# A change to a kernel

A Trainium2 kernel in Tile. Each change is traced through the code before it is run; then its result is given, and at the end why.

## The inputs

From the reference program:

~~~python
D_MODEL = 1024
BATCH = 1
SEQ = 512
DEPTH = 2
HEAD_DIM = 64
N_HEADS = D_MODEL // HEAD_DIM
N_HEADS_A = N_HEADS // 4
N_HEADS_B = N_HEADS // 4
N_HEADS_C = N_HEADS - N_HEADS_A - N_HEADS_B
WIDTH_A = N_HEADS_A * HEAD_DIM
WIDTH_B = N_HEADS_B * HEAD_DIM
WIDTH_C = N_HEADS_C * HEAD_DIM
DIFF_DIM = HEAD_DIM // 2
ROPE_THETA = 500000.0
ROPE_FRACTION = 4
Q_BLOCK = 128
MOBA_BLOCK = 256
MOBA_TOPK = 3
MOBA_Q_CHUNK = 32
DILATED_PATTERNS = ((128, 1), (512, 4), (2048, 16))
SW_BLOCK = 128
D_FF = ((8 * D_MODEL // 3 + 255) // 256) * 256
CONV_WIDTH = 3
EPS = 1e-6
NEG_INF = -1e30
kernel_name = 'hybrid_diff_moba_dilated_block'
_drawn_inputs = setup_inputs
def setup_inputs(seed: int = 0) -> dict:
    key = jax.random.key(seed)
    ks = jax.random.split(key, 16)
    nrm = jax.random.normal
    return {
        'x': nrm(ks[0], (BATCH, SEQ, D_MODEL), jnp.float32),
        'positions': jnp.broadcast_to(jnp.arange(SEQ, dtype=jnp.int32)[None, :], (BATCH, SEQ)),
        'g_mix': 1.0 + 0.02 * nrm(ks[1], (DEPTH, D_MODEL), jnp.float32),
        'w_in': nrm(ks[2], (DEPTH, D_MODEL, 3 * D_MODEL), jnp.float32) * D_MODEL ** -0.5,
        'w_out': nrm(ks[3], (DEPTH, D_MODEL, D_MODEL), jnp.float32) * D_MODEL ** -0.5,
        'lambda_q1': 0.1 * nrm(ks[4], (DEPTH, DIFF_DIM), jnp.float32),
        'lambda_k1': 0.1 * nrm(ks[5], (DEPTH, DIFF_DIM), jnp.float32),
        'lambda_q2': 0.1 * nrm(ks[6], (DEPTH, DIFF_DIM), jnp.float32),
        'lambda_k2': 0.1 * nrm(ks[7], (DEPTH, DIFF_DIM), jnp.float32),
        'g_diff': 1.0 + 0.02 * nrm(ks[8], (DEPTH, HEAD_DIM), jnp.float32),
        'g_ffn': 1.0 + 0.02 * nrm(ks[9], (DEPTH, D_MODEL), jnp.float32),
        'w_up': nrm(ks[10], (DEPTH, D_MODEL, 2 * D_FF), jnp.float32) * D_MODEL ** -0.5,
        'conv_w': nrm(ks[11], (DEPTH, CONV_WIDTH, 2 * D_FF), jnp.float32) * CONV_WIDTH ** -0.5,
        'conv_b': 0.01 * nrm(ks[12], (DEPTH, 2 * D_FF), jnp.float32),
        'w_down': nrm(ks[13], (DEPTH, D_FF, D_MODEL), jnp.float32) * D_FF ** -0.5,
        'g_final': 1.0 + 0.02 * nrm(ks[14], (D_MODEL,), jnp.float32),
    }
def setup_inputs(seed=0):
    import zlib
    import numpy as np
    out = dict(_drawn_inputs(seed))
    spreads = {}
    factors = {'g_mix': 2.684,
     'lambda_q2': 6.561,
     'g_diff': 4.505,
     'g_ffn': 2.777,
     'conv_b': 5.673,
     'g_final': 2.871}
    for name, (base, spread) in spreads.items():
        noise = np.random.default_rng([zlib.crc32(name.encode()), seed]).standard_normal(out[name].shape)
        drawn = base * np.exp(spread * noise) if base else spread * noise
        out[name] = __import__('jax').numpy.asarray(drawn.astype(out[name].dtype))
    for name, factor in factors.items():
        out[name] = (out[name] * factor).astype(out[name].dtype)
    return out
~~~

## The kernel

This version passes the check below. Parts that the changes do not touch are left out, as marked.

~~~python
import math
from collections import deque
from contextlib import ExitStack
import numpy as np
import concourse.bass as bass
import concourse.tile as tile
from concourse import mybir
from concourse._compat import with_exitstack
F = mybir.dt.float32
FR = mybir.dt.float32r
I32 = mybir.dt.int32
AF = mybir.ActivationFunctionType
OP = mybir.AluOpType
S, D, DEPTH, DFF = 512, 1024, 2, 2816
NT = S // 128
KD = D // 128
NF = DFF // 128
EPS = 1e-6
THETA = 500000.0
NEG = -1e30
SC64 = 64.0 ** -0.5
SC32 = 32.0 ** -0.5
MAGIC = 1.5 * 2.0 ** 23
PI_IN = 3.1415925
RAW_BUFS, HL_BUFS, PAGES, NORM_PAGES, QUADS, SIDE_BANKS, WIDE = 5, 4, 16, 7, 10, 4, 3
FOLDS = [(0, 6), (6, 6), (12, 6)]
PLAIN = (18, 4)
PRIO = 300
FOLD_UNITS = [("w1", 0), ("w1", 1), ("w2", 0), ("w2", 1), ("w1", 2), ("w2", 2),
              ("w3", 0), ("w4", 0), ("w3", 1), ("w4", 1), ("w3", 2), ("w4", 2)]
def _two_pi_parts():
    c1 = 6.25
    c2 = 34.0 / 1024.0
    rest = 2.0 * math.pi - c1 - c2
    e = math.floor(math.log2(abs(rest)))
    c3 = round(rest * 2.0 ** (4 - e)) * 2.0 ** (e - 4)
    return c1, c2, c3, rest - c3
def _inv_freq(rot):
    half = rot // 2
    j = np.arange(half, dtype=np.float32) * np.float32(2.0) / np.float32(rot)
    return np.power(np.float32(THETA), -j).astype(np.float32)
def _rope_consts():
    c = np.zeros((128, 4), np.float32)
    inv = _inv_freq(16)
    for p in range(128):
        r = p % 64
        if r < 16:
            c[p] = (inv[r % 8], -1.0 if r < 8 else 1.0, 1.0, 0.0)
        else:
            c[p] = (0.0, 1.0, 0.0, 1.0)
    return c
@with_exitstack
def kernel_body(
    ctx: ExitStack,
    tc: tile.TileContext,
    x: bass.AP,
    positions: bass.AP,
    g_mix: bass.AP,
    w_in: bass.AP,
    w_out: bass.AP,
    lambda_q1: bass.AP,
    lambda_k1: bass.AP,
    lambda_q2: bass.AP,
    lambda_k2: bass.AP,
    g_diff: bass.AP,
    g_ffn: bass.AP,
    w_up: bass.AP,
    conv_w: bass.AP,
    conv_b: bass.AP,
    w_down: bass.AP,
    g_final: bass.AP,
    rope_c: bass.AP,
    out: bass.AP,
):
    nc = tc.nc
    in_order = [False]
    class Ordered:
        def __init__(self, engine):
            self.engine = engine
        def __getattr__(self, name):
            f = getattr(self.engine, name)
            def call(*a, **k):
                i = f(*a, **k)
                if in_order[0]:
                    tc.keep_in_program_order(i)
                return i
            return call
    V, A, G, T = Ordered(nc.vector), Ordered(nc.scalar), Ordered(nc.gpsimd), Ordered(nc.tensor)
    const = ctx.enter_context(tc.tile_pool(name="const", bufs=1))
    sb = ctx.enter_context(tc.tile_pool(name="sb", bufs=1))
    pp = ctx.enter_context(tc.tile_pool(name="pp", bufs=1, space=bass.MemoryType.PSUM))
    NORM = {"gbc", "hn", "o", "ya", "ra", "sh", "yf"}
    def page(name, dtype=F, shape=(128, 512)):
        norm = name in NORM
        return sb.tile(list(shape), dtype, name=name, tag="pg" if norm else "ap",
                       bufs=NORM_PAGES if norm else PAGES)
    def quad(name, dtype=FR):
        return sb.tile([128, 4, 512], dtype, name=name, tag="quad", bufs=QUADS)
    SIDE = {"gb", "sc", "ptp", "pv", "ov", "stk", "htp", "cvp", "upv", "dz", "dw"}
    def bank(name, dtype=F, shape=(128, 512)):
        side = name in SIDE
        return pp.tile(list(shape), dtype, name=name, tag="side" if side else "main",
                       bufs=SIDE_BANKS if side else 8 - SIDE_BANKS)
    def stat(name, n=8):
        return sb.tile([128, 8], F, name=name, tag="stat", bufs=24)[:, :n]
    tables = {"load": None, "ops": []}
    def behind(ins, prev):
        tc.add_manual_dep(ins.ins, prev.ins.name,
                          mybir.DependencyInfo(mybir.DependencyClass.NoSync, mybir.DependencyReason.DATA),
                          reason="one table set at a time")
    def table_set(name):
        p = A.preload_act_table_set(name)
        for i in tables["ops"]:
            behind(p, i)
        if tables["load"] is not None:
            behind(p, tables["load"])
        tables.update(load=p, ops=[])
    def act(out, in_, func, **kw):
        i = A.activation(out, in_, func, **kw)
        behind(i, tables["load"])
        tables["ops"].append(i)
    LN_EXP = "natural_log_exp_and_others"
    SILU = "silu_and_others"
    units = []
    def add_tok(w, l, rows, pieces):
        for r in rows:
            units.append(("t", w, l, r, pieces))
    def add_feat(w, l, c0):
        units.append(("f", w, l, c0, None))
    KTILES = [(0, 2), (2, 2), (4, 2), (6, 2)]
    PLAIN_ROWS = [(PLAIN[0] + k, 2) for k in range(0, PLAIN[1], 2)]
    def add_up(l, f0, n):
        for f in range(f0, f0 + n):
            add_feat(w_up, l, 128 * f)
            add_feat(w_up, l, DFF + 128 * f)
    for l in range(DEPTH):
        add_tok(w_in, l, KTILES, [(0, 512)])
        add_tok(w_in, l, KTILES, [(512, 256), (1280, 256)])
        add_tok(w_in, l, KTILES, [(2560, 512)])
        for p in range(2):
            add_feat(w_in, l, 768 + 128 * p)
            add_feat(w_in, l, 1024 + 128 * p)
        for p in range(4):
# ... lines 144 to 160 left out
    RAWS = {"t": 1, "f": 1, "w1": 1, "w2": 0, "w3": 1, "w4": 0}
    def raw_tile(shape=(128, 2, 512)):
        return sb.tile(list(shape), F, name="raw", tag="raw", bufs=RAW_BUFS)
    def emit_dma(force=False):
        u = n_dma[0]
        if u >= len(units) or (not force and n_raw[0] + RAWS[units[u][0]] > RAW_BUFS):
            return False
        n_dma[0] += 1
        kind, w, l, a, pieces = units[u]
# ... lines 170 to 190 left out
        raws[u] = raw
        return True
    adding = deque()
    def quarters(l, a):
        return w_down[l, a * 128:(a + 2) * 128, :].rearrange("(k p) (c n) -> p k c n", k=2, c=2)
    def add_now(dst, src):
        tc.keep_in_program_order(nc.gpsimd.dma_start(out=dst, in_=src, accum_op=OP.add))
    def add_loaded():
        while adding:
            add_now(*adding.popleft())
    def sum_steps(l, a):
        b = quarters(l, a)
        tt = sb.tile([128, 2, 512], F, name="tt", tag="qkst", bufs=WIDE)
        kept[l, a] = tt
        tc.keep_in_program_order(nc.sync.dma_start(out=tt, in_=b[:, 0]))
        return [lambda: add_now(tt, b[:, :, 1]), lambda: add_now(tt[:, 0], b[:, 1, 1])]
    def hi_lo(src, shape=(128, 2, 512), n=None):
        hi = sb.tile(list(shape), FR, name="whi", tag="whi", bufs=HL_BUFS)
        lo = sb.tile(list(shape), FR, name="wlo", tag="wlo", bufs=HL_BUFS)
        n = n or shape[1]
        A.copy(hi[:, 0:n], src)
        V.tensor_tensor(out=lo[:, 0:n], in0=src, in1=hi[:, 0:n], op=OP.subtract)
        return hi, lo
    def emit_split():
        u = n_split[0]
        if u >= len(units):
            return
        while n_dma[0] <= u:
            emit_dma(True)
        n_split[0] += 1
        raw = raws.pop(u)
        kind, _, l, a, _ = units[u]
        with tc.high_priority(PRIO if u > 3 else 0):
            if kind == "t":
                split[u] = hi_lo(raw[:, 0:a[1]], n=a[1])
                n_raw[0] -= 1
            elif kind == "f":
                split[u] = hi_lo(raw, (128, KD, 128))
                n_raw[0] -= 1
            elif kind in ("w1", "w3"):
                split[u] = hi_lo(raw)
                n_raw[0] -= 1
            elif kind == "w2":
                tt = kept[l, a]
                split[u] = hi_lo(tt)
                add_now(tt[:, 0], quarters(l, a)[:, 1, 0])
            else:
                split[u] = hi_lo(kept.pop((l, a))[:, 0:1], n=1)
        while emit_dma():
            pass
    def use(n=1, ahead=2):
        u0 = n_used[0]
        n_used[0] += n
        while n_split[0] < min(u0 + max(n, 1 + ahead), len(units)):
            emit_split()
        return [split.pop(u) for u in range(u0, u0 + n)]
    now, credit, ratio = [0.0], [0.0], [0.0]
    queues = {k: deque() for k in "EFVTS"}
    class Step:
        __slots__ = ("cost", "fn", "deps", "done")
        def __init__(self, cost, fn, deps=()):
            self.cost, self.fn, self.deps, self.done = cost, fn, deps, None
        def ready(self, force):
            for s, lat in self.deps:
                if s.done is None or (not force and now[0] < s.done + lat):
                    return False
            return True
    def push(kind, cost, fn, deps=()):
        s = Step(cost, fn, tuple(deps))
        queues[kind].append(s)
        return s
    def run_one(force=False):
        for f in ([False, True] if force else [False]):
            for q in queues.values():
                if q and q[0].ready(f):
                    s = q.popleft()
                    s.fn()
                    now[0] += s.cost
                    credit[0] -= s.cost
                    s.done = now[0]
                    return True
        return False
    def tick(us):
        now[0] += us
        credit[0] = min(credit[0] + us * ratio[0], 2.0)
        while credit[0] > 0 and run_one():
            pass
    def drain(step):
        while step.done is None:
            assert run_one(True)
    X = [[const.tile([128, 512], F, name=f"x{t}_{c}") for c in range(2)] for t in range(NT)]
    def load_x(t):
        for c in range(2):
            nc.sync.dma_start(out=X[t][c], in_=x[0, t * 128:(t + 1) * 128, c * 512:(c + 1) * 512])
    gbc = {}
    def load_g(key, src):
        g = [page("gbc") for _ in range(2)]
        for c in range(2):
            s = src[c * 512:(c + 1) * 512]
            nc.sync.dma_start(out=g[c], in_=bass.AP(tensor=s.tensor, offset=s.offset, ap=[[0, 128], [1, 512]]))
        gbc[key] = g
    g_row = [page("g_row", F, (1, 512)) for _ in range(2)]
    for c in range(2):
        nc.scalar.dma_start(out=g_row[c], in_=g_mix[0:1, 512 * c:512 * c + 512])
    load_x(0)
    emit_dma()
    for t in range(1, NT):
        load_x(t)
        if t < 3:
            emit_dma()
    c_pos_t = const.tile([128, NT], I32, name="c_pos_t")
    nc.sync.dma_start(out=c_pos_t, in_=positions[0].rearrange("(t p) -> p t", p=128))
    in_order[0] = True
    jp = const.tile([128, 128], I32, name="jp")
    G.iota(jp, pattern=[[1, 128]], base=0, channel_multiplier=-1)
    ident = const.tile([128, 128], F, name="ident")
    V.tensor_scalar(out=ident, in0=jp, scalar1=0.0, scalar2=None, op0=OP.is_equal)
    identr = const.tile([128, 128], FR, name="identr")
    V.tensor_copy(identr, ident)
    ones = const.tile([1, 128], F, name="ones")
    V.memset(ones, 1.0)
    eps_t = const.tile([128, 1], F, name="eps_t")
    V.memset(eps_t, EPS)
    halfpi = const.tile([128, 1], F, name="halfpi")
    V.memset(halfpi, math.pi / 2)
    m_causal = const.tile([128, 512], F, name="m_causal")
    m_dilated = const.tile([128, 512], F, name="m_dilated")
    dist = page("dist", I32)
    G.iota(dist, pattern=[[-1, 512]], base=384, channel_multiplier=1)
    d_mask, c_mask, w_mask = page("d", I32), page("c"), page("w")
    def mask_steps():
        d, c, w = d_mask, c_mask, w_mask
        ts, tt = V.tensor_scalar, V.tensor_tensor
        def count(m):
            ts(out=d, in0=dist, scalar1=m, scalar2=None, op0=OP.bitwise_and)
            ts(out=w, in0=d, scalar1=0.0, scalar2=None, op0=OP.is_equal)
            tt(out=c, in0=c, in1=w, op=OP.add)
        def bias(n):
            ts(out=w, in0=c, scalar1=float(n), scalar2=math.log(n) / SC64, op0=OP.is_equal, op1=OP.mult)
            tt(out=m_dilated, in0=m_dilated, in1=w, op=OP.add)
        def clear():
            ts(out=w, in0=dist, scalar1=0.0, scalar2=None, op0=OP.is_ge)
            tt(out=c, in0=c, in1=w, op=OP.mult)
            ts(out=m_dilated, in0=c, scalar1=0.0, scalar2=NEG, op0=OP.is_equal, op1=OP.mult)
# ... lines 335 to 346 left out
    ropec = const.tile([128, 4], F, name="ropec")
    nc.sync.dma_start(out=ropec, in_=rope_c)
    lam_in = const.tile([128, 4, DEPTH * 32], F, name="lam_in")
    for i, s in enumerate((lambda_q1, lambda_k1, lambda_q2, lambda_k2)):
        nc.sync.dma_start(out=lam_in[:, i, :],
                            in_=bass.AP(tensor=s.tensor, offset=s.offset, ap=[[0, 128], [1, DEPTH * 32]]))
    gd = const.tile([128, DEPTH], F, name="gd")
    for l in range(DEPTH):
# ... lines 355 to 357 left out
    CP = _two_pi_parts()
    def sincos(ang, k, r, sin, cos, sign):
        V.tensor_scalar(out=k, in0=ang, scalar1=1.0 / (2.0 * math.pi), scalar2=MAGIC, op0=OP.mult, op1=OP.add)
        V.tensor_scalar(out=k, in0=k, scalar1=MAGIC, scalar2=None, op0=OP.subtract)
        src = ang
        for c in CP:
            V.scalar_tensor_tensor(out=r, in0=k, scalar=-c, in1=src, op0=OP.mult, op1=OP.add)
            src = r
        V.tensor_scalar(out=r, in0=r, scalar1=PI_IN, scalar2=-PI_IN, op0=OP.min, op1=OP.max)
        act(sin, r, AF.Sin, scale=sign)
        V.scalar_tensor_tensor(out=k, in0=r, scalar=-1.0, in1=r, op0=OP.mult, op1=OP.max)
        act(cos, k, AF.Sin, scale=-1.0, bias=halfpi)
    cc_t = const.tile([128, NT, 8], F, name="cc_t")
    sn_t = const.tile([128, NT, 8], F, name="sn_t")
    def rope_tokens():
        inv = _inv_freq(8)
        pos = stat("pos_t", NT)
        V.tensor_copy(pos, c_pos_t)
        ang = const.tile([128, NT, 4], F, name="ang_t")
        k = const.tile([128, NT, 4], F, name="k_t")
        r = const.tile([128, NT, 4], F, name="r_t")
        for j in range(4):
            V.tensor_scalar(out=ang[:, :, j], in0=pos, scalar1=float(inv[j]), scalar2=None, op0=OP.mult)
        sincos(ang, k, r, sn_t[:, :, 4:8], cc_t[:, :, 0:4], 1.0)
        V.tensor_copy(cc_t[:, :, 4:8], cc_t[:, :, 0:4])
        V.tensor_scalar(out=sn_t[:, :, 0:4], in0=sn_t[:, :, 4:8], scalar1=-1.0, scalar2=None, op0=OP.mult)
    def over_rows(row):
        b = bank("gb")
        T.matmul(b, lhsT=ones, rhs=row, start=True, stop=True)
        return b
    cos_f = const.tile([128, 512], F, name="cos_f")
    sin_f = const.tile([128, 512], F, name="sin_f")
    def rope_features():
        pi, pf = page("pos_i", I32, (1, 512)), page("pos_f", F, (1, 512))
        nc.gpsimd.dma_start(out=pi, in_=positions[0:1, :])
        ang, k, r = page("ang"), page("k"), page("r")
        V.tensor_copy(pf, pi)
        V.tensor_scalar(out=ang, in0=over_rows(pf), scalar1=ropec[:, 0:1], scalar2=None, op0=OP.mult)
        sincos(ang, k, r, sin_f, cos_f, ropec[:, 1:2])
        V.tensor_scalar(out=sin_f, in0=sin_f, scalar1=ropec[:, 2:3], scalar2=None, op0=OP.mult)
        V.tensor_scalar(out=cos_f, in0=cos_f, scalar1=ropec[:, 2:3], scalar2=ropec[:, 3:4],
                        op0=OP.mult, op1=OP.add)
    nlam = const.tile([128, DEPTH], F, name="nlam")
# ... lines 401 to 416 left out
    bones = const.tile([128, 128], F, name="bones")
    V.memset(bones, 0.0)
    for h in range(2):
        V.memset(bones[64 * h:64 * h + 64, 64 * h:64 * h + 64], 1.0 / 64.0)
    in_order[0] = False
    convs = {}
    def load_conv(l):
        n = 2 * NF
        r1, r2 = (page("cvr", F, (128, 128)) for _ in range(2))
        cw = conv_w[l].rearrange("w (f p) -> (w f) p", p=128)
        cb = conv_b[l].rearrange("(f p) -> f p", p=128)
        nc.gpsimd.dma_start(out=r1, in_=cw[0:128, :])
        nc.gpsimd.dma_start(out=r2[0:3 * n - 128, :], in_=cw[128:3 * n, :])
        nc.gpsimd.dma_start(out=r2[3 * n - 128:4 * n - 128, :], in_=cb)
        convs[l] = (r1, r2)
    def make_conv(l):
        r1, r2 = convs[l]
        m = 8 * NF - 128
        b = bank("cvp")
        T.transpose(b[:, 0:128], r1, ident)
        T.transpose(b[:, 128:128 + m], r2[0:m, :], ident[0:m, 0:m])
        t = sb.tile([128, 8 * NF], F, name="conv", tag="conv", bufs=1)
        A.copy(t, b[:, 0:8 * NF])
        convs[l] = t
    ssum, hn, begun = {}, {}, set()
    def add_squares(t, scr, src, more):
        if t not in ssum:
            ssum[t] = stat("ss")
        st = ssum[t]
        j = 4 if more else 5
        A.activation(scr, src, AF.Square, accum_out=st[:, j:j + 1])
        if more:
            V.tensor_scalar(out=st[:, 0:1], in0=st[:, 4:5], scalar1=1.0 / D, scalar2=EPS if t not in begun else st[:, 0:1],
                            op0=OP.mult, op1=OP.add)
            V.tensor_scalar(out=st[:, 1:2], in0=st[:, 0:1], scalar1=-0.5, scalar2=None, op0=OP.mult)
            begun.add(t)
    def square(t, c, key):
        h = page("hn")
        hn.setdefault(t, []).append(h)
        add_squares(t, h, X[t][c], c == 0)
        if key is not None:
            G.tensor_tensor(out=h, in0=X[t][c], in1=gbc[key][c], op=OP.mult)
    def rstd_of(t):
        st = ssum.pop(t)
        begun.discard(t)
        y, s = st[:, 2:3], st[:, 5:6]
        act(y, s, AF.Ln, scale=1.0 / D, bias=st[:, 0:1])
        V.tensor_scalar(out=st[:, 1:2], in0=s, scalar1=-0.5 / D, scalar2=st[:, 1:2], op0=OP.mult, op1=OP.add)
        act(y, y, AF.Exp, scale=-0.5)
        V.tensor_scalar(out=st[:, 3:4], in0=y, scalar1=y, scalar2=st[:, 1:2], op0=OP.mult, op1=OP.mult)
        V.tensor_scalar(out=st[:, 3:4], in0=st[:, 3:4], scalar1=1.5, scalar2=y, op0=OP.add, op1=OP.mult)
        return st[:, 3:4]
    def norm(t, g=None):
        r = rstd_of(t)
        for c in range(2):
            if g is None:
                V.tensor_scalar(out=hn[t][c], in0=hn[t][c], scalar1=r, scalar2=None, op0=OP.mult)
            else:
                V.scalar_tensor_tensor(out=hn[t][c], in0=X[t][c], scalar=r, in1=g[c], op0=OP.mult, op1=OP.mult)
    hT = {}
    def new_hT():
        hT["hi"] = [quad("hTh") for _ in range(2)]
        hT["lo"] = [quad("hTl") for _ in range(2)]
    def hT_of(t):
        h = hn.pop(t)
        for c in range(2):
            b = bank("htp", F, (128, 4, 128))
            for k in range(4):
                T.transpose(b[:, k, :], h[c][:, 128 * k:128 * k + 128], ident)
            hi = hT["hi"][c][:, :, 128 * t:128 * t + 128]
            lo = hT["lo"][c][:, :, 128 * t:128 * t + 128]
            A.copy(hi, b)
            V.tensor_tensor(out=lo, in0=b, in1=hi, op=OP.subtract)
        now[0] += 0.9
    def three(o, ah, al, bh, bl, first, last):
        T.matmul(o, lhsT=ah, rhs=bh, start=first, stop=False)
        T.matmul(o, lhsT=ah, rhs=bl, start=False, stop=False)
        T.matmul(o, lhsT=al, rhs=bh, start=False, stop=last)
    def tok_mm(o, act, t, wts, ks, first, last):
        n = sum(len(k) for k in ks)
        i = 0
        for (wh, wl), kk in zip(wts, ks):
            for j, k in enumerate(kk):
                ah, al = act(k)
                sl = slice(128 * t, 128 * t + 128)
                three(o, ah[:, sl], al[:, sl], wh[:, j, :], wl[:, j, :], first and i == 0, last and i == n - 1)
                i += 1
        return n * 0.65
    def act_h(k):
        return hT["hi"][k // 4][:, k % 4, :], hT["lo"][k // 4][:, k % 4, :]
    def tok_group(name, evac, joint_first=False, hooks=None):
        banks = [bank(name) for _ in range(NT)]
        if joint_first:
            wts = use(4, 0)
            for t in range(NT):
                if hooks:
                    hooks(t)
                us = 0.0
                for i in range(4):
                    us += tok_mm(banks[t], act_h, t, wts[i:i + 1], [(2 * i, 2 * i + 1)], i == 0, i == 3)
                    if t == NT - 1 and i < 3:
                        emit_split()
                evac(t, banks[t])
                tick(us)
            return
        for i in range(4):
            wts = use()
            for t in range(NT):
                us = tok_mm(banks[t], act_h, t, wts, [(2 * i, 2 * i + 1)], i == 0, i == 3)
                if i == 3:
                    evac(t, banks[t])
                tick(us)
    def feat_group(name):
        b = bank(name)
        (wh, wl), = use()
        for k in range(KD):
            ah, al = act_h(k)
            three_f(b, wh[:, k, :], wl[:, k, :], ah, al, k == 0, k == KD - 1)
            if k % 2:
                tick(1.3)
        return b
    def three_f(o, wh, wl, ah, al, first, last):
        T.matmul(o, lhsT=wh, rhs=ah, start=first, stop=False)
        T.matmul(o, lhsT=wh, rhs=al, start=False, stop=False)
        T.matmul(o, lhsT=wl, rhs=ah, start=False, stop=last)
    def add_x(t, c, b):
        V.tensor_tensor(out=X[t][c], in0=b, in1=X[t][c], op=OP.add)
    att = {}
    def start_attention(l):
        att.clear()
        att.update(l=l, fin={}, order=[])
    def qk_rope_tokens(t, b):
        if t == 0:
            att["sq"] = [quad("sq") for _ in range(2)]
            att["sk"] = [quad("sk") for _ in range(2)]
        y, r = page("ya"), page("ra", F, (128, 16, 8))
        A.copy(y, b)
        yv = y.rearrange("p (g d) -> p g d", d=32)
        cc = cc_t[:, t, None, :].to_broadcast([128, 16, 8])
        V.tensor_tensor(out=r[:, :, 0:4], in0=yv[:, :, 4:8], in1=sn_t[:, t, None, 0:4].to_broadcast([128, 16, 4]),
                        op=OP.mult)
        V.tensor_tensor(out=r[:, :, 4:8], in0=yv[:, :, 0:4], in1=sn_t[:, t, None, 4:8].to_broadcast([128, 16, 4]),
                        op=OP.mult)
        V.tensor_tensor(out=yv[:, :, 0:8], in0=yv[:, :, 0:8], in1=cc, op=OP.mult)
        V.tensor_tensor(out=yv[:, :, 0:8], in0=yv[:, :, 0:8], in1=r, op=OP.add)
        tiles = []
        for qk in range(2):
            w = sb.tile([128, 8, 128], FR, name="qkst", tag="qkst", bufs=WIDE)
            src = y[:, 256 * qk:256 * qk + 256].rearrange("p (m d) -> p m d", d=32)[:, :, None, :].to_broadcast([128, 8, 2, 32])
            if qk == 0:
                wv = w.rearrange("p m (u s d) -> p m s u d", u=2, s=2)
            else:
                wv = w.rearrange("p m (s u d) -> p m s u d", u=2, s=2)
            hi, lo = wv[:, :, 0], wv[:, :, 1]
            A.copy(hi, src)
            V.tensor_tensor(out=lo, in0=src, in1=hi, op=OP.subtract)
            tiles.append(w)
        def stack():
            for qk in range(2):
                for pr in range(2):
                    p = bank("stk", FR, (128, 4, 128))
                    for m in range(4):
                        T.transpose(p[:, m, :], tiles[qk][:, 4 * pr + m, :], identr)
                    dst = att["sk" if qk else "sq"][pr][:, :, 128 * t:128 * t + 128]
                    (A.copy if pr else V.tensor_copy)(dst, p)
        return stack
    def rope_feature(b, name):
        sh, y = page("sh"), page("yf")
        V.stream_shuffle(out=sh, in_=b, mask=[(i + 8) % 16 if i < 16 else i for i in range(32)])
        V.tensor_tensor(out=y, in0=b, in1=cos_f, op=OP.mult)
        V.tensor_tensor(out=sh, in0=sh, in1=sin_f, op=OP.mult)
        V.tensor_tensor(out=y, in0=y, in1=sh, op=OP.add)
        hi = [page(name + "h", FR) for _ in range(2)]
        lo = hi if name == "q" else [page("kl", FR) for _ in range(2)]
        for h in range(2):
            own, other = slice(64 * h, 64 * h + 64), slice(64 - 64 * h, 128 - 64 * h)
            A.copy(hi[h][own], y[own])
            V.tensor_tensor(out=lo[h][other if name == "q" else own], in0=y[own], in1=hi[h][own], op=OP.subtract)
            if name == "k":
                A.copy(hi[h][other], y[own])
                A.copy(lo[h][other], lo[h][own])
        return hi, lo
    def softmax(ps, dst, i, mask, sc, acc):
        n = 128 * (i + 1)
        V.tensor_tensor_reduce(out=dst, in0=ps, in1=mask[:, 512 - n:512], op0=OP.add, op1=OP.min,
                               scale=-sc, scalar=3e38, accum_out=acc[0])
        act(dst, dst, AF.Exp, scale=-1.0, bias=acc[0], accum_out=acc[1])
    def p_views(x3, x20, x1):
        return {3: x3, 2: x20[:, 0:384], 0: x20[:, 384:512], 1: x1}
    def add_pair(kind, pr, mixq, slot, vsrc, qk=None, mask=None, vdep=()):
        st = {}
        l = att["l"]
        order = att["order"]
        def score(h, i):
            n = 128 * (i + 1)
            m = max(n, 256)
            if i == 3:
                if h == 0:
                    st["p"], st["x1"] = {}, page("p1")
                st["p"][h] = p_views(page("p3"), page("p20"), st["x1"][:, 256 * h:256 * h + 256])
            q, k, kl = qk[0][0][h], qk[1][0][h], qk[1][1][h]
            sl = slice(128 * i, 128 * i + 128)
            b, p, s = bank("sc"), st["p"][h][i], stat("sm", 3)
            T.matmul(b[:, 0:m], lhsT=q[:, sl], rhs=k[:, 0:m], start=True, stop=False)
            T.matmul(b[:, 0:m], lhsT=q[:, sl], rhs=kl[:, 0:m], start=False, stop=True)
            softmax(b[:, 0:n], p, i, mask, SC64, (s[:, 0:1], s[:, 1:2]))
            V.reciprocal(s[:, 2:3], s[:, 1:2])
            G.tensor_scalar(out=p, in0=p, scalar1=s[:, 2:3], scalar2=1.0, op0=OP.mult, op1=OP.mult)
        def score_diff(h, i):
            n = 128 * (i + 1)
            m = max(n, 256)
            if i == 3:
# ... lines 629 to 631 left out
                st["p"][h] = st["e"][0]
            sq, sk = att["sq"][pr], att["sk"][pr]
            s = stat("sm")
            bs = [bank("sc") for _ in range(2)]
            for c in range(2):
                T.matmul(bs[c][:, 0:m], lhsT=sq[:, 2 * h + c, 128 * i:128 * i + 128], rhs=sk[:, 2 * h + c, 0:m],
                         start=True, stop=True)
            for c in range(2):
                softmax(bs[c][:, 0:n], st["e"][c][i], i, m_causal, SC32, (s[:, c:c + 1], s[:, 2 + c:3 + c]))
# ... lines 641 to 643 left out
            V.scalar_tensor_tensor(out=e0, in0=e0, scalar=s[:, 4:5], in1=e1, op0=OP.mult, op1=OP.add)
        def trans(h, part):
            p = st["p"][h]
            st.setdefault("pt", {})
            if part == 2:
                if h == 0:
                    st["x2"] = page("pt2")
                dst = st["x2"][:, 256 * h:256 * h + 256]
            else:
                dst = page("pt")
            js = {0: [0], 1: [1, 3], 2: [2]}[part]
            b = bank("ptp")
            o = 0
            for j in js:
                st["pt"][h, j] = dst[:, o:o + 512 - 128 * j]
                for i in range(j, NT):
                    T.transpose(b[:, o:o + 128], p[i][:, 128 * j:128 * j + 128], ident)
                    o += 128
            A.copy(dst[:, 0:o], b[:, 0:o])
        def value():
            st["o"] = bank("pv")
            for j in range(NT):
                for h in range(2):
                    T.matmul(st["o"][64 * h:64 * h + 64, 128 * j:512], lhsT=vsrc(j, h), rhs=st["pt"][h, j],
                             start=j == 0, stop=j == NT - 1)
        def finish():
            o = st["o"]
            if slot == 0:
                att[mixq] = (quad("mixh"), quad("mixl"))
            mh, ml = att[mixq]
            A.copy(mh[:, slot, :], o)
            V.tensor_tensor(out=ml[:, slot, :], in0=o, in1=mh[:, slot, :], op=OP.subtract)
        def finish_diff0():
            sq = page("osq")
            A.activation(sq, st["o"], AF.Square)
            st["sq"] = sq
        def finish_diff1():
            o = st["o"]
            if slot == 0:
                att[mixq] = (quad("mixh"), quad("mixl"))
            mh, ml = att[mixq]
            v = bank("ov")
            T.matmul(v, lhsT=bones, rhs=st["sq"], start=True, stop=True)
            y, a = st["sq"], page("oa")
            act(y, v, AF.Ln, bias=eps_t)
            act(y, y, AF.Exp, scale=-0.5)
            V.scalar_tensor_tensor(out=a, in0=v, scalar=EPS, in1=y, op0=OP.add, op1=OP.mult)
            V.tensor_tensor(out=a, in0=a, in1=y, op=OP.mult)
            V.tensor_scalar(out=a, in0=a, scalar1=-0.5, scalar2=1.5, op0=OP.mult, op1=OP.add)
            V.tensor_tensor(out=a, in0=a, in1=y, op=OP.mult)
            V.scalar_tensor_tensor(out=a, in0=o, scalar=gd[:, l:l + 1], in1=a, op0=OP.mult, op1=OP.mult)
            A.copy(mh[:, slot, :], a)
            V.tensor_tensor(out=ml[:, slot, :], in0=a, in1=mh[:, slot, :], op=OP.subtract)
        deps = list(att.get("avail", ()))
        if len(order) >= 2:
            deps.append((order[-2], 0.0))
        s_last = {}
        if kind == "A":
            for h in range(2):
                for i in (3, 2, 1, 0):
                    s_last[h] = push("S", 0.35, lambda h=h, i=i: score_diff(h, i), deps)
                    deps = []
        else:
            for h in range(2):
                for i in (3, 2, 1, 0):
                    s_last[h] = push("S", 0.12 * (i + 1), lambda h=h, i=i: score(h, i), deps)
                    deps = []
        t_done = {}
        for h in range(2):
            for part in range(3):
                t_done[h, part] = push("T", 0.45, lambda h=h, part=part: trans(h, part), [(s_last[h], 4.0)])
        v = push("V", 2.2, value, [(t, 1.0) for t in t_done.values()] + list(vdep))
        order.append(v)
        if kind == "A":
            f0 = push("F", 0.0, finish_diff0, [(v, 0.3)])
            f = push("F", 0.9, finish_diff1, [(f0, 1.2)])
        else:
            f = push("F", 0.0, finish, [(v, 0.3)])
        att["fin"][mixq, slot] = f
    def mixer(l, first):
        start_attention(l)
        last = {}
        def ev_qk(t, b):
            if t:
                last["e"]()
                now[0] += 1.0
            last["e"] = qk_rope_tokens(t, b)
        ratio[0] = 0.0
        if first:
            in_order[0] = True
            first_group(ev_qk)
            in_order[0] = True
            lambdas()
            in_order[0] = False
            table_set(SILU)
            rope_features()
            table_set(LN_EXP)
        else:
            tok_group("qka", ev_qk, True, hooks_next)
        begun = Step(0.0, None)
        begun.done = now[0]
        e = push("E", 1.0, last["e"], [(begun, 6.0)])
        att["avail"] = [(e, 1.5)]
        ratio[0] = 0.55
        vab = quad("vab", F)
        vc = quad("vc", F)
        for v in (vab, vc):
            G.memset(v[:, 0, 0:1], 0.0)
        got_v = Step(0.0, None)
        for pr in range(2):
            add_pair("A", pr, "mixab", pr, lambda j, h, pr=pr: vab[:, j, 128 * pr + 64 * h:128 * pr + 64 * h + 64],
                     vdep=[(got_v, 1.5)])
        att["avail"] = []
        tok_group("vab", lambda t, b: A.copy(vab[:, t, :], b))
        got_v.done = now[0]
        tok_group("vc", lambda t, b: A.copy(vc[:, t, :], b))
        ratio[0] = 0.75
        for p in range(6):
            q = rope_feature(feat_group("qf"), "q")
            k = rope_feature(feat_group("kf"), "k")
            c = push("E", 0.0, lambda: None)
            att["avail"] = [(c, 3.0)]
            if p < 2:
                add_pair("B", p, "mixab", 2 + p,
                         lambda j, h, p=p: vab[:, j, 256 + 128 * p + 64 * h:256 + 128 * p + 64 * h + 64],
                         (q, k), m_causal)
            else:
                add_pair("C", p - 2, "mixc", p - 2,
                         lambda j, h, p=p: vc[:, j, 128 * (p - 2) + 64 * h:128 * (p - 2) + 64 * h + 64],
                         (q, k), m_dilated)
        load_g(("ffn", l), g_ffn[l])
        load_conv(l)
        def act_m(k):
            mh, ml = att["mixab" if k < 4 else "mixc"]
            return mh[:, k % 4, :], ml[:, k % 4, :]
        for k in range(4):
            drain(att["fin"]["mixab", k])
        for c in range(2):
            banks = [bank("op") for _ in range(NT)]
            for i in range(2):
                wts = use()
                for t in range(NT):
                    us = tok_mm(banks[t], act_m, t, wts, [(2 * i, 2 * i + 1)], i == 0, i == 1)
                    if i == 1:
                        add_x(t, c, banks[t])
                    tick(us)
        for k in range(2):
            drain(att["fin"]["mixc", k])
        wts = use(2)
        new_hT()
        for t0 in (0, 2):
            banks = {(t, c): bank("op") for t in (t0, t0 + 1) for c in range(2)}
            for t in (t0, t0 + 1):
                for c in range(2):
                    us = tok_mm(banks[t, c], act_m, t, wts[c:c + 1], [(4, 5)], True, False)
                    tick(us)
                if t0:
                    hT_of(t - 2)
            if t0 == 0:
                for k in range(2, 4):
                    drain(att["fin"]["mixc", k])
                wts += use(2, 0)
            for t in (t0, t0 + 1):
                for c in range(2):
                    us = tok_mm(banks[t, c], act_m, t, wts[2 + c:3 + c], [(6, 7)], False, True)
                    add_x(t, c, banks[t, c])
                    square(t, c, ("ffn", l))
                    now[0] += us
                norm(t)
    def mlp(l, nxt):
        cv = convs[l]
        def conv(b, j, name):
            u = page(name)
            A.activation(u, b, AF.Identity, scale=cv[:, 88 + j:89 + j], bias=cv[:, 132 + j:133 + j])
            for n in (1, 2):
                w = cv[:, 44 * (2 - n) + j:44 * (2 - n) + j + 1]
                V.scalar_tensor_tensor(out=u[:, n:512], in0=b[:, 0:512 - n], scalar=w, in1=u[:, n:512],
                                       op0=OP.mult, op1=OP.add)
            return u
        def first_group():
            wts = use(4, 0)
            bs = [bank("up") for _ in range(4)]
            for i in range(2):
                for g in range(4):
                    wh, wl = wts[g]
                    for k in range(KD):
                        ah, al = act_h(k)
                        sl = slice(256 * i, 256 * i + 256)
                        three_f(bs[g][:, sl], wh[:, k, :], wl[:, k, :], ah[:, sl], al[:, sl],
                                k == 0, k == KD - 1)
                    now[0] += 2.6
                    if i == 0 and g in (1, 2):
                        hT_of(1 + g)
                    if i == 1 and g:
                        emit_split()
            table_set(SILU)
            return bs
        def gated(cg, cvl):
            V.tensor_tensor(out=cvl, in0=cg, in1=cvl, op=OP.mult)
            return cvl
        def parts(dst, j, n, src):
            src = src.rearrange("p (n t) -> p n t", n=n)
            A.copy(dst[:, j:j + n], src)
            V.tensor_tensor(out=dst[:, 4 + j:4 + j + n], in0=src, in1=dst[:, j:j + n], op=OP.subtract)
        def new_qa(g0):
            qa = sb.tile([128, 8, 256], FR, name="ga", tag="quad", bufs=QUADS)
            parts(qa, 0, 1, g0[:, 0:256])
            return qa
        def sums(g0, g1):
            a, b = page("s12"), page("s34")
            lo, hi = slice(0, 256), slice(256, 512)
            G.tensor_tensor(out=a[:, lo], in0=g1[:, hi], in1=g0[:, hi], op=OP.subtract)
            G.tensor_tensor(out=a[:, hi], in0=a[:, lo], in1=g0[:, lo], op=OP.add)
            G.tensor_tensor(out=b[:, lo], in0=g0[:, lo], in1=g0[:, hi], op=OP.subtract)
            G.tensor_tensor(out=b[:, hi], in0=a[:, hi], in1=g1[:, lo], op=OP.subtract)
            return a, b
        def new_qs(ab):
            qs = sb.tile([128, 8, 256], FR, name="gs", tag="quad", bufs=QUADS)
            for i in range(2):
                parts(qs, 2 * i, 2, ab[i])
            return qs
        def product(banks, q, j, w, c, start):
            wh, wl = w
            for t in range(2):
                sl = slice(128 * t, 128 * t + 128)
                for i, (x, y) in enumerate(((j, wh), (j, wl), (4 + j, wh))):
                    T.matmul(banks[t], lhsT=q[:, x, sl], rhs=y[:, c, :], start=start and i == 0, stop=False,
                             skip_group_check=True)
            now[0] += 1.36
        def take():
            n_used[0] += 1
            return split.pop(n_used[0] - 1)
        last, cgs, gates, steps, later = [None], {}, {}, deque(), []
        def finish_conv():
            if last[0] is None:
                return None
            b, v, f = last[0]
            last[0] = None
            u = conv(b, NF * v + f, "cv" if v else "cg")
            if v:
                gates[f] = gated(cgs.pop(f), u)
                return f
            cgs[f] = u
            later.insert(0, lambda: act(u, u, AF.Silu))
            return None
        def block(v, f, extra=None):
# ... lines 890 to 896 left out
            add_loaded()
            while n_split[0] < min(n_used[0] + 3, len(units)):
                emit_split()
            work = later[:]
            later.clear()
            for w in work:
                w()
            if done is not None and extra:
                extra(done)
            if steps:
                steps.popleft()()
            last[0] = (b, v, f)
        def fold(pairs, hold):
# ... lines 910 to 912 left out
            def w(kind, i):
                while (kind, i) not in ws:
                    ws[FOLD_UNITS[len(ws)]] = take()
                return ws[kind, i]
            def p(n, i):
# ... lines 918 to 927 left out
                elif n == 2:
                    product(bx, qa, 1, w("w3", i), 0, False)
                elif n == 3:
                    product(bz, qs, 3, w("w3", i), 1, False)
                else:
                    product(bw, qa, 2, w("w4", i), 0, False)
            tt = V.tensor_tensor
            c1, u2, u3, u4 = ([page(n) for _ in range(2)] for n in ("dc", "du", "dv", "dt"))
# ... lines 936 to 985 left out
            for t in range(2):
                tt(out=X[t][1], in0=u2[t], in1=bz[t], op=OP.subtract)
            if hold is not None:
                later.append(hold)
            def rest():
                for t in range(2):
                    tt(out=X[2 + t][0], in0=bw[t], in1=u4[t], op=OP.add)
# ... lines 993 to 999 left out
        def quads_of(f):
            if f % 2 == 0:
                qas[f] = new_qa(gates[f])
                return
            g0, g1 = gates.pop(f - 1), gates.pop(f)
            qa = qas.pop(f - 1)
            parts(qa, 1, 2, g1)
            ab = sums(g0, g1)
            def finish():
                pairs.append((qa, new_qs(ab)))
            later.append(finish)
# ... lines 1011 to 1013 left out
        def plain(f):
            if not gh:
                gh.append(quad("gh"))
                gl.append(quad("gl"))
            j = f - PLAIN[0]
            g = gates.pop(f)
            A.copy(gh[0][:, j, :], g)
            V.tensor_tensor(out=gl[0][:, j, :], in0=g, in1=gh[0][:, j, :], op=OP.subtract)
        in_order[0] = True
        f = 2
        for f0, n in FOLDS:
            trees = [None] * 3
            for j in range(3):
                def load(j=j):
                    trees[j] = sum_steps(l, f0 + 2 * j)
                    if j:
                        trees[j - 1][0]()
                steps.append(load)
            steps.append(lambda: (trees[2][0](), trees[0][1]()))
            steps.append(lambda: trees[1][1]())
            steps.append(lambda: trees[2][1]())
            while f < f0 + n + 2:
                for v in range(2):
                    block(v, f, quads_of if f <= f0 + n else None)
                f += 1
            if f0 + n == PLAIN[0]:
                def hold():
                    plain(PLAIN[0])
                    later.append(lambda: plain(PLAIN[0] + 1))
            else:
                def hold(f=f):
                    quads_of(f - 2)
                    later.append(lambda: quads_of(f - 1))
            now_pairs, pairs = pairs, []
            fold(now_pairs, hold)
# ... lines 1049 to 1052 left out
        plain(finish_conv())
        in_order[0] = False
        gh, gl = gh[0], gl[0]
        f0, n = PLAIN
        def act_g(k):
            return gh[:, k - f0, :], gl[:, k - f0, :]
        load_g(nxt, g_final if l + 1 == DEPTH else g_mix[l + 1])
        ks = [tuple(range(k0, k0 + m)) for k0, m in PLAIN_ROWS]
        for c in range(2):
            banks = [bank("dn") for _ in range(NT)]
            if c == 0:
                for i, k in enumerate(ks):
                    wts = use()
                    for t in range(NT):
                        us = tok_mm(banks[t], act_g, t, wts, [k], i == 0, i == len(ks) - 1)
                        if i == len(ks) - 1:
                            add_x(t, c, banks[t])
                            square(t, c, nxt)
                        now[0] += us
                table_set(LN_EXP)
                continue
            wts = use(len(ks))
            if l + 1 == DEPTH:
                in_order[0] = True
                last_half(banks, act_g, wts, ks, nxt)
                continue
            new_hT()
            for t in range(NT):
                us = tok_mm(banks[t], act_g, t, wts, ks, True, True)
                add_x(t, c, banks[t])
                square(t, c, nxt)
                now[0] += us
                norm(t)
                if t >= 2:
                    hT_of(t - 2)
    def last_half(banks, act_g, wts, ks, nxt):
        r = {}
        def scale(t, c):
            o = hn[t][c]
            if c:
                V.tensor_scalar(out=o, in0=o, scalar1=r[t], scalar2=None, op0=OP.mult)
            else:
                A.activation(o, o, AF.Copy, scale=r[t])
            q = nc.scalar if t == NT - 1 and c == 0 else nc.sync
            q.dma_start(out=out[0, t * 128:(t + 1) * 128, c * 512:(c + 1) * 512], in_=o)
        def add(t, b, p):
            V.tensor_tensor(out=X[t][1][:, p], in0=b, in1=X[t][1][:, p], op=OP.add)
        def squares(t, p, more):
            h = hn[t][1][:, p]
            add_squares(t, h, X[t][1][:, p], more)
            G.tensor_tensor(out=h, in0=X[t][1][:, p], in1=gbc[nxt][1][:, p], op=OP.mult)
        whole = slice(0, 512)
        for t in range(NT - 1):
            tok_mm(banks[t], act_g, t, wts, ks, True, True)
            if t:
                scale(t - 1, 0)
# ... lines 1109 to 1111 left out
            hn[t].append(page("hn"))
            squares(t, whole, False)
            if t < NT - 2:
                r[t] = rstd_of(t)
# ... lines 1116 to 1119 left out
        for b, p in zip(two, halves):
            w = [(wh[:, :, p], wl[:, :, p]) for wh, wl in wts]
            tok_mm(b[:, 0:256], act_g, t, w, ks, True, True)
        add(t, two[0][:, 0:256], halves[0])
        r[t - 1] = rstd_of(t - 1)
        add(t, two[1][:, 0:256], halves[1])
        squares(t, halves[0], True)
        for c in range(2):
            scale(t - 1, c)
        squares(t, halves[1], False)
        r[t] = rstd_of(t)
        for c in range(2):
            scale(NT - 1, c)
    def hooks_next(t):
        if t in (1, 2):
            hT_of(t + 1)
# ... lines 1136 to 1138 left out
    def first_group(evac):
        wts = {}
        def mm(t, i):
            us = tok_mm(first_banks[t], act_h, t, wts[i], [(2 * i, 2 * i + 1)], i == 0, i == 3)
            if i == 3:
                evac(t, first_banks[t])
            now[0] += us
        def squares(n):
            for c in range(2):
                square(n, c, None)
# ... lines 1149 to 1151 left out
        for n in range(NT):
# ... lines 1153 to 1160 left out
            else:
                table_set(SILU)
                rope_tokens()
                table_set(LN_EXP)
                in_order[0] = False
                next(masks)
            for t in range(n):
                mm(t, n)
            for i in range(n + 1):
                mm(n, i)
                if n == NT - 1 and i < n:
                    emit_split()
    for l in range(DEPTH):
# ... lines 1174 to 1176 left out
_INS = ["x", "positions", "g_mix", "w_in", "w_out", "lambda_q1", "lambda_k1", "lambda_q2", "lambda_k2",
        "g_diff", "g_ffn", "w_up", "conv_w", "conv_b", "w_down", "g_final"]
def build(arrays):
    import concourse.bacc as bacc
    nc = bacc.Bacc("TRN2", target_bir_lowering=False, num_devices=1, dynamic_dma_scratch_size=2048)
    args = [nc.dram_tensor(n, a.shape, mybir.dt.from_np(a.dtype), kind="ExternalInput").ap()
            for n, a in arrays.items()]
    args.append(nc.dram_tensor("out_0_dram", (1, S, D), F, kind="ExternalOutput").ap())
    with tile.TileContext(nc) as tc:
        kernel_body(tc, *args)
    return nc
def kernel(**inputs):
    from concourse.bass_utils import run_bass_kernel_spmd
    arrays = {f"in_{n}_dram": np.ascontiguousarray(inputs[n]) for n in _INS}
    arrays["in_rope_c_dram"] = _rope_consts()
    nc = build(arrays)
    r = run_bass_kernel_spmd(nc, [arrays], core_ids=[0])
    return r.results[0]["out_0_dram"]
~~~

## The check

Each version is built for the chip and then run in the instruction-level simulator with its race detector on. The run must end, and the outputs must be finite and agree with the reference within bounds. A version can fail by a data race, a semaphore race, a deadlock, NaN or inf, wrong values, a read of memory that it has not written, or a refusal by the build. The simulator fills memory that was never written with NaN and refuses most reads of bytes that still belong to an earlier tile. Tile gives a tile its slot at its first write; tiles of one tag take their slots in the order in which the code first writes them, while other ready work may be reordered; a deadlock over slots is found when the kernel is built.

## Change 1, to the kernel above

~~~diff
--- before.py
+++ after.py
@@ -73,7 +73,7 @@
     out: bass.AP,
 ):
     nc = tc.nc
-    in_order = [False]
+    in_order, te_order = [False], [False]
     class Ordered:
         def __init__(self, engine):
             self.engine = engine
@@ -81,7 +81,7 @@
             f = getattr(self.engine, name)
             def call(*a, **k):
                 i = f(*a, **k)
-                if in_order[0]:
+                if in_order[0] or (te_order[0] and self.engine is nc.tensor):
                     tc.keep_in_program_order(i)
                 return i
             return call
@@ -272,7 +272,7 @@
         return False
     def tick(us):
         now[0] += us
-        credit[0] = min(credit[0] + us * ratio[0], 2.0)
+        credit[0] = min(credit[0] + us * ratio[0], 0.5 if te_order[0] else 2.0)
         while credit[0] > 0 and run_one():
             pass
     def drain(step):
@@ -532,8 +532,7 @@
         for k in range(KD):
             ah, al = act_h(k)
             three_f(b, wh[:, k, :], wl[:, k, :], ah, al, k == 0, k == KD - 1)
-            if k % 2:
-                tick(1.3)
+            tick(0.69)
         return b
     def three_f(o, wh, wl, ah, al, first, last):
         T.matmul(o, lhsT=wh, rhs=ah, start=first, stop=False)
@@ -706,12 +705,12 @@
         else:
             for h in range(2):
                 for i in (3, 2, 1, 0):
-                    s_last[h] = push("S", 0.12 * (i + 1), lambda h=h, i=i: score(h, i), deps)
+                    s_last[h] = push("S", (0.25, 0.25, 0.35, 0.46)[i], lambda h=h, i=i: score(h, i), deps)
                     deps = []
         t_done = {}
         for h in range(2):
             for part in range(3):
-                t_done[h, part] = push("T", 0.45, lambda h=h, part=part: trans(h, part), [(s_last[h], 4.0)])
+                t_done[h, part] = push("T", 0.45, lambda h=h, part=part: trans(h, part), [(s_last[h], 7.0)])
         v = push("V", 2.2, value, [(t, 1.0) for t in t_done.values()] + list(vdep))
         order.append(v)
         if kind == "A":
@@ -758,11 +757,12 @@
         got_v.done = now[0]
         tok_group("vc", lambda t, b: A.copy(vc[:, t, :], b))
         ratio[0] = 0.75
+        te_order[0] = True
         for p in range(6):
             q = rope_feature(feat_group("qf"), "q")
             k = rope_feature(feat_group("kf"), "k")
             c = push("E", 0.0, lambda: None)
-            att["avail"] = [(c, 3.0)]
+            att["avail"] = [(c, 7.0)]
             if p < 2:
                 add_pair("B", p, "mixab", 2 + p,
                          lambda j, h, p=p: vab[:, j, 256 + 128 * p + 64 * h:256 + 128 * p + 64 * h + 64],
@@ -776,6 +776,7 @@
         def act_m(k):
             mh, ml = att["mixab" if k < 4 else "mixc"]
             return mh[:, k % 4, :], ml[:, k % 4, :]
+        te_order[0] = False
         for k in range(4):
             drain(att["fin"]["mixab", k])
         for c in range(2):
~~~

### Trace

1. The hunks in order.
- Hunk 1: new flag `te_order`, initially False.
- Hunk 2: `Ordered.call` pins TensorE instructions to program order while `te_order[0]` is set.
- Hunk 3: the credit cap in `tick` falls from 2.0 to 0.5 while the flag is set.
- Hunk 4: `feat_group` ticks 0.69 after every k instead of 1.3 after odd k; queued steps land inside the accumulation into the "main" bank.
- Hunk 5: costs of B/C score steps rise; T steps follow `s_last[h]` by 7.0 instead of 4.0. Tags touched: "ap" (16 pages), "side" (4 banks), "stat" (24).
- Hunks 6 and 7: the flag is set before `for p in range(6)`, the `avail` latency becomes 7.0, and the flag is cleared before the drains.

2. Values. No operand, shape or slice changes. Does the closure state still get written before it is read? `ready` returns False while `s.done is None`, even when forced, and each queue pops only its head. So `trans` follows `s_last[h]`, `value` follows all six `trans`, `finish` follows `value`. Writers precede readers in trace order whatever the costs.

3. PSUM groups. Steps now fall after even k as well. Does a foreign `start=True` clear the open group's bits? The Trainium skill, page "PSUM — Partial Sum Buffer", states that such a matmul clears bits only in its own bank. "qf" and "kf" are not in `SIDE`, while "sc", "ptp", "pv", "ov" are, so the banks are distinct. Each tick comes after a whole `three_f`, and `value` issues its eight matmuls in one call.

4. Page lifetimes in tag "ap", from the code.
- `rope_feature` q: 2 pages "qh". k: 2 "kh" + 2 "kl". "sh" and "yf" are in `NORM`, a different tag. Head h pages are last read by `score(h, 0)`.
- `score(0,3)`: "p1", "p3", "p20"; `score(1,3)`: "p3", "p20". Last read by the transposes in `trans`.
- `trans`: "pt", "pt", "pt2" for h=0, "pt", "pt" for h=1; five pages, last read by `value`.
One pair thus uses 6 + 5 + 5 = 16 pages, not all at once.

5. Why pinning matters. Each page above is freed after its last reader, and most last readers above are TensorE instructions. If more than 16 pages are live at one trace point, the page's writer (`A.copy(dst[:, 0:o], b[:, 0:o])`, `V.tensor_tensor_reduce(out=dst, ...)`) waits for a later TensorE reader, while pinned TensorE instructions need that write or a side bank behind it. The question is the peak count.

6. Rate. A `feat_group` gives 8 × 0.69 = 5.52 of tick time and 8 × 0.5175 = 4.14 of credit; one trip of p gives 8.28. A pair costs S 2 × 1.31 = 2.62, T 6 × 0.45 = 2.7, V 2.2, total 7.52. The margin is 0.76, and idle ticks bank only 0.5. Latency chain of one pair: 7.0 to the first score, 7.0 to `trans`, 1.0 to `value`. A trip advances `now` by 11.04 plus step costs.

7. The gate. `deps.append((order[-2], 0.0))` is evaluated before `order.append(v)`, so the first score of pair n needs `value` of pair n−2 done. At most two pairs sit between first score and `value`. Nothing gates `rope_feature`: it takes six pages each trip.

8. Steady trip by hand, pair n pushed at time 0, assuming no backlog. Step c runs at the first tick, about 0.69, so scores are ready at 7.69. Priority is "EFVTS".
- During the next qf group (8 ticks), pair n−1's T and V steps run. If they fall here, `now` passes 7.69 inside the group, but credit 4.14 is below T + V = 4.9.
- After qf: pair n holds 6, q of n+1 adds 2, pair n−1 holds up to 5 "pt": 13.
- During kf: `value` of n−1 finishes (8 live), scores of n: `score(0,3)` +3 = 11, `score(0,0)` frees qh, kh, kl of head 0 = 8, `score(1,3)` +2 = 10, the end frees 3 = 7.
- After kf: +4 = 11 (5 p pages, 6 of n+1).
- Next qf: `trans(0,·)` adds 3 and frees p3, p20 of head 0; `trans(1,·)` adds 2, frees 3: peak about 14. A q rope arriving mid-way gives 16.
The steady state fits, with a margin of zero to two pages.

9. Entry. Backlog from the A pairs: each costs 2.8 + 2.7 + 2.2 + 0.9 = 8.6, two 17.2, plus E 1.0. The vab and vc groups give 32 ticks × 1.3 × 0.55 = 22.9 credit over at least 41.6 time, cap still 2.0. Early ticks are lost to the 6.0 + 1.5 latency (about six ticks, 2.0 kept), leaving about 20.6 against 18.2; the longer T latency of 7.0 adds idle ticks. A small remainder of pair A1 can spill into trip p=0, where 8.28 credit has no other use, so it is gone before B0 is pushed. The page use of `score_diff` is in lines left out, as is the rest of `mask_steps`.

10. First trips. p=0 ends with 6 live. p=1 qf: no step costs, `now` reaches 5.52 < 7.69; q rope makes 8. kf: scores ready at its fourth tick; five ticks give 0.5 + 4 × 0.5175 = 2.57 credit against costs 0.46, 0.35, 0.25, 0.25 twice; the eighth step starts with credit above zero (2.57 − 2.37). All scores finish; k rope makes 5 + 6 = 11.
p=2 qf: `trans(0,·)` is ready 7.0 after `score(0,0)`, roughly tick 7; B1 scores need 7.69, reached about the end. With three "pt" added and two p pages freed, 12, q rope 14. kf: `trans(1,0)` 15, `trans(1,1)` 16 then p1 freed, and `trans(1,2)` frees the rest: 5 pt + 6 + 2 = 13.

11. If `trans(1,·)` or `value` is not yet ready, S fills the gap: `score(0,3)` of B1 adds 3. After the last `trans`, `value` needs 1.0, two ticks, so B1 scores start: 13 + 3 = 16. `value` then frees 5, giving 11, at a debt of 2.2 credit, over four ticks. B1 scores stay unfinished at the k rope: 11 + 4 = 15, or 12 if head 0 is done. An earlier gap, before `trans(1,0)` is ready, would give 14 + 3 = 17 and then 19, but head 1 trails head 0 by only about 2.7 time, which three T steps (1.35 cost plus three ticks) cover.

12. Later trips lag further, since kf of p=2 holds 4.14 credit against about 6 of work. With B1 lagging, p=3 qf runs its remaining scores (1.5 to 2), q rope arrives: p pages 5, C0 6, q 2 = 13. C0 scores are ready and ungated while B1's `trans` sits out 7.0: +3, −3, +2, −3, peak 16, ending at 12; B1 `trans` peaks near 15; k rope adds 4 with 5 pt, 5 p, 2 q live: 16. After the loop the flag is off and the drains allocate no rope pages.

13. Side banks: "pv" lives from `value` to `finish`, 0.3 later with priority F; "sc" and "ptp" are read within their step. At most two or three of four are live.

14. Weighing. Values and PSUM flags are untouched. The riskiest new effect is slot exhaustion in "ap" under pinned TensorE order; hand counts peak at 16, bounded by `deps.append((order[-2], 0.0))` and the frees at `score(h, 0)`. The margin is nil, so a build-time deadlock is the possible fault, but none is certain. The forecast is a narrow pass.

Verdict before the run: it passes the check (chance of passing: 57 in 100).

### Result

The version deadlocked.

~~~text
DeadlockException: Deadlock detected!
Tile cvr_2268 (needed by I-2270, InstDMACopy from kernel.py::429) is waiting for a slot of tag 'ap' of pool 'sb' (bufs=16); all of that tag's slots are held by cvr_2267, kh_2014, kh_2251, kh_2252, kl_2016, kl_2253, kl_2254, p1_2156, p20_2158, p3_2157, p3_2200, pt2_2230, pt_2220, qh_1927, qh_2121, qh_2122.
Tile ptp_2356 (needed by I-2357, InstMatmult from kernel.py::83) is waiting for a slot of tag 'side' of pool 'pp' (bufs=4); all of that tag's slots are held by ptp_2289, ptp_2329, ptp_2336, pv_2305.
Tile whi_2844 (needed by I-2846, InstTensorCopy from kernel.py::83) is waiting for a slot of tag 'whi' (without tag= or offset=, a tile's tag is its name) of pool 'sb' (bufs=4); all of that tag's slots are held by whi_2470, whi_2535, whi_2617, whi_2657.
Tile op_2723 (needed by I-2727, InstMatmult from kernel.py::83) is waiting for a slot of tag 'main' of pool 'pp' (bufs=4); all of that tag's slots are held by op_2627, op_2628, op_2629, op_2630.
Tile raw_2848 (needed by I-2849, InstDMACopy from kernel.py::182) is waiting for a slot of tag 'raw' (without tag= or offset=, a tile's tag is its name) of pool 'sb' (bufs=5); all of that tag's slots are held by raw_2346, raw_2474, raw_2539, raw_2621, raw_2661.
If the tiles on a line above must be live at the same time, raise bufs= for their tag or give some of them another tag.
  line 1193, in kernel: nc = build(arrays)
  line 1186, in build: with tile.TileContext(nc) as tc:
~~~

## Trying a fix

The first line is the root: `cvr_2268`, second page of `load_conv`, finds all 16 "ap" slots held: six of pair 5 (`qh_2121` to `kl_2254`), head 1 of pair 4 (`qh_1927`, `kh_2014`, `kl_2016`), four pair-4 score pages, `pt_2220`, `pt2_2230` and `cvr_2267`. By the numbering the latter two pt pages are likely pair 3's, with `pv_2305` its value. Their `value` needs another "pt", first written after `load_conv`; `score(1, 2)` of pair 4 likewise writes its p20 afterwards. Both queue behind `cvr_2268`, and `cvr_2267` waits for `make_conv`. The smaller credit cap and longer latencies carry this backlog past the loop, which step 12 does not count against `load_conv`. One repair is to keep the long-lived cvr pages behind the attention pages. After the last mixc drain no attention step remains; the pacing stays whole.

~~~diff
--- before.py
+++ after.py
@@ -773,5 +773,4 @@
                          (q, k), m_dilated)
         load_g(("ffn", l), g_ffn[l])
-        load_conv(l)
         def act_m(k):
             mh, ml = att["mixab" if k < 4 else "mixc"]
@@ -804,4 +803,5 @@
                 for k in range(2, 4):
                     drain(att["fin"]["mixc", k])
+                load_conv(l)
                 wts += use(2, 0)
             for t in (t0, t0 + 1):
~~~

Without cvr, 15 of the 16 slots are held, so the outstanding "pt" page fits, `value` runs and three pages return, leaving 12 or 13 plus the next transposes. Every attention page is then written before cvr. `make_conv` reads the pages after the mixer, likely in the left-out loop at the end, so the load still precedes it. The remaining risk is a similar full count in the pinned region of the second layer, which the first fault may have hidden. A pass is more likely than not. Chance of passing: 76 in 100.

The patched version passed the check.

The run confirms that moving `load_conv(l)` behind the last "mixc" drain removes the deadlock, with the pin, cap and latencies all kept; the patched version was not run on a chip. The patch cures the fault. It gives up requesting the "cvr" loads before the output projection. The forecast's "leaving 12 or 13" should read 13: 15 + 1 − 3. It guessed where the unprinted call of `make_conv` stands.

## Why change 1 failed

The deciding rule is the check's stated one: tiles of one tag are first written in code order, so a page that cannot get a slot holds back every later page of its tag, even one whose use would free slots. `load_conv` stands at the same place in the kernel before the change, where shorter latencies, cheaper scores per head (1.20 against 1.31) and the cap of 2.0 likely left a smaller backlog.

On a chip. The build stops while the instructions are being ordered, so no program exists and nothing reaches a chip.

The trace in hindsight. Step 12 ended with "After the loop the flag is off and the drains allocate no rope pages" and assumed nothing else there draws on "ap". No step visited `load_conv(l)`, printed before the drains; "cvr" is absent from `NORM`, and step 4's list omitted it. Step 12's own count of 16 after a k rope, plus two, gives 18 against `PAGES` of 16.

Step 4 charged "p20" to `score(1,3)`; its slot comes at the first write, in `score(1,2)`. Likewise head 0's "p20" takes its slot in `score(0,2)` and "p1" in `score(0,1)`, not in `score(0,3)`. Step 13's "At most two or three of four are live" fails: the message shows four held, likely because the copies out are blocked. Step 5 blamed pinned TensorE order, but the patched version keeps the pin, and the blocked work is traced after `te_order[0] = False`; no run tested the pin's share alone. Step 1's "costs of B/C score steps rise" holds only for i = 0 and 1 and for the sum; for i = 2 and 3 they fall, from 0.36 to 0.35 and from 0.48 to 0.46.

To carry over. When a change delays the queued steps that free pages of a shared tag, list every allocation under that tag, including loads just after the loop, and add them to the backlog at loop exit. A count that already equals `bufs` makes the next page wait. The wait can end only when some work that frees a slot needs no page of that tag first written after the waiting one; it deadlocks when all such work needs one.
